# Adaptively normalised transformer block: retention, MLP, forgetting attention, top-two expert mixture

A Trainium2 kernel in Tile, and a series of changes to it. Each change is traced through the code, then its result is given.

The kernel carries 256 tokens of width 1024 through retention, an MLP, forgetting attention and an eight-expert top-two mixture, keeping the residual in `hT` and later in `htok`. `Stream` loads weight items by DMA into `raw` tiles, and each `step` on an item without `use` makes one half: a Scalar copy writes the F32R part `hi` and a Vector subtraction writes the remainder `lo`. `half` pops the oldest made half, refills ahead of use and calls `tick`, which advances the generators in `side`; TensorE then runs the three products of `PASSES`. PSUM tiles come from `bank`, with four slots each for the tags `mm` and `at`. Tile draws the semaphores from the accesses, rings and pools supply the slots, and most of the body is written under `tc.manual_schedule()`.

## The inputs

The reference program's inputs, by name, type and shape:

~~~text
x: float32 [1, 256, 1024]
c: float32 [1, 1024]
ada_w: float32 [2, 1024, 6144]
ada_b: float32 [2, 6144]
norm_g: float32 [2, 2, 1024]
ret_w_in: float32 [1, 1024, 6144]
ret_w_o: float32 [1, 2048, 1024]
kv_ada_w: float32 [1024, 2048]
kv_ada_b: float32 [2048]
kv_norm_g: float32 [1024]
fox_w_kv: float32 [1024, 2048]
fox_w_f: float32 [1024, 16]
fox_b_f: float32 [16]
fox_w_qg: float32 [1, 1024, 2048]
fox_w_o: float32 [1, 1024, 1024]
ffn_w_gate: float32 [1, 1024, 2816]
ffn_w_up: float32 [1, 1024, 2816]
ffn_w_down: float32 [1, 2816, 1024]
router_w: float32 [1, 1024, 8]
router_b: float32 [1, 8]
moe_w_gate: float32 [1, 8, 1024, 3584]
moe_w_up: float32 [1, 8, 1024, 3584]
moe_w_down: float32 [1, 8, 3584, 1024]
final_ada_w: float32 [1024, 2048]
final_ada_b: float32 [2048]
final_norm_g: float32 [1024]
~~~

## The kernel

This version passes the check below. Parts that the changes do not touch are left out, as marked.

~~~python
from contextlib import ExitStack
from functools import partial
import numpy as np
import concourse.bass as bass
import concourse.tile as tile
from concourse import mybir
from concourse._compat import with_exitstack
F32 = mybir.dt.float32
F32R = mybir.dt.float32r
I32 = mybir.dt.int32
AF = mybir.ActivationFunctionType
OP = mybir.AluOpType
AX = mybir.AxisListType
PSUM = bass.MemoryType.PSUM
D, S, KT, TT = 1024, 256, 8, 2
EPS = 1e-6
RH, CHUNK = 4, 64
FH = 16
DFF, NE, DFE = 2816, 8, 3584
NEG = -1e30
def constants():
    f = np.float32
# ... lines 23 to 41 left out
def trunk(ctx: ExitStack, tc: tile.TileContext, x, c, ada_w, ada_b, norm_g, ret_w_in, ret_w_o,
# ... lines 43 to 47 left out
    def pool(name, bufs=1, **kw):
        return tc.tile_pool(name=name, bufs=bufs, reuse_waits="tile", **kw)
# ... lines 50 to 52 left out
    BANKS = {"mm": 4, "at": 4}
    def bank(shape, name="pm", tag="mm"):
        return ps.tile(shape, F32, tag=tag, bufs=BANKS[tag], name=name)
    def row_bcast(src, offset, n):
        return bass.AP(tensor=src.tensor, offset=src.offset + offset, ap=[[0, 128], [1, n]])
    def rearr(src, offset, pitch, kt, n):
        return bass.AP(tensor=src.tensor, offset=src.offset + offset,
                       ap=[[pitch, 128], [128 * pitch, kt], [1, n]])
    class Ring:
        def __init__(self, tag, dtype, n):
            self.tag, self.dtype, self.n = tag, dtype, 0
            self.base, self.more, self.phase = [(wp, n)], [], None
        def extend(self, p, n, phase):
            self.more, self.phase, self.n = [(p, n)], phase, 0
        def size(self, phase):
            return sum(k for _, k in self.slots(phase))
        def slots(self, phase):
            return (self.more if phase is not None and phase == self.phase else []) + self.base
        def tile(self, shape, phase=None):
            slots = self.slots(phase)
            i = self.n % sum(k for _, k in slots)
            self.n += 1
            for p, k in slots:
                if i < k:
                    return p.tile(shape, self.dtype, tag=self.tag, bufs=k, name=self.tag)
                i -= k
    NR, NW = 4, 6
    rawr, hir, lor = Ring("raw", F32, NR), Ring("whi", F32R, NW), Ring("wlo", F32R, NW)
    class Stream:
        def __init__(self):
            self.items, self.loaded, self.used, self.h = [], 0, 0, 0
            self.raws, self.made = {}, []
        def load(self, upto):
            while self.loaded < min(upto, len(self.items)):
                it = self.items[self.loaded]
                raw = rawr.tile(it["shape"], it.get("phase"))
                nc.sync.dma_start(raw, it["src"])
                self.raws[self.loaded] = raw
                self.loaded += 1
        def step(self, later):
            it = self.items[self.used]
            self.load(self.used + rawr.size(it.get("phase")))
            raw = self.raws[self.used]
            if "use" in it:
                later.append(partial(it["use"], raw, self.h))
                self.h = 1 - self.h
                if self.h == 0:
                    self.done()
                return
            _, k, n = it["shape"]
            i = self.h
            if it["by"] == "n":
                part, hs = raw[:, :, i * n // 2:(i + 1) * n // 2], [128, k, n // 2]
            else:
                part, hs = raw[:, i * k // 2:(i + 1) * k // 2, :], [128, k // 2, n]
            if it["native"]:
                self.made.append((part, None))
            else:
                hi = hir.tile(hs, it["phase"])
                act.copy(hi, part)
                lo = lor.tile(hs, it["phase"])
                later.append(partial(vec.tensor_tensor, lo, part, hi.bitcast(F32), op=OP.subtract))
                self.made.append((hi, lo))
            self.h = 1 - i
            if self.h == 0:
                self.done()
        def done(self):
            del self.raws[self.used]
            self.used += 1
        def fill(self, spare=2, steps=3):
            later = []
            while self.used < len(self.items) and steps > 0:
                it = self.items[self.used]
                held = sum(lo is not None for _, lo in self.made)
                if "use" not in it and held >= hir.size(it["phase"]) - spare:
                    break
                self.step(later)
                steps -= 1
            return later
        def half(self, fill=True):
            while not self.made:
                self.start()
            w = self.made.pop(0)
            later = self.fill() if fill else []
            tick()
            for f in later:
                f()
            return w
        def start(self):
            later = []
            self.step(later)
            for f in later:
                f()
    stream = Stream()
    side, queue = [], []
    def tick():
        for g in side[::-1]:
            if next(g, "end") == "end":
                side.remove(g)
        if queue:
            g = queue.pop(0)
            if next(g, "end") != "end":
                side.append(g)
    def flush():
        while side or queue:
            tick()
    def split(hi, lo, src):
        act.copy(hi, src)
        vec.tensor_tensor(lo, src, hi.bitcast(F32), op=OP.subtract)
    p1 = ctx.enter_context(ExitStack())
    np1 = p1.enter_context(pool("np1"))
    rpool = lambda name, bufs=1: pool(name, bufs, side="right")
    order = ctx.enter_context(ExitStack())
    order.enter_context(tc.manual_schedule())
    xin_pool = ctx.enter_context(ExitStack())
    xp = xin_pool.enter_context(rpool("xp"))
    crow = xp.tile([8, 128], F32, name="crow")
    nc.sync.dma_start(crow, c.rearrange("b (k p) -> (b k) p", p=128))
    cm = keep.tile([128, 904], F32, name="cm")
    nc.sync.dma_start(cm[:, :256], misc[:, :256])
    ident, ones, tri, stri, iota = (cm[:, i * 128:(i + 1) * 128] for i in range(5))
    fmask, prio = cm[:, 640:896], cm[:, 896:904]
    xt = xp.tile([128, TT, D], F32, name="xt")
    nc.sync.dma_start(xt, x.rearrange("b (t p) d -> p (b t) d", p=128))
    invd = keep.tile([128, 1], F32, name="invd")
    vec.memset(invd, 1.0 / D)
    epsc = keep.tile([128, 1], F32, name="epsc")
    vec.memset(epsc, EPS)
    csil = keep.tile([128, KT], F32, name="csil")
    vcol = keep.tile([128, 152], F32, name="vcol")
    ng = lambda i: vcol[:, 112 + i * 8:120 + i * 8]
    kvg = vcol[:, 144:152]
    hT = np1.tile([128, KT, S], F32, name="hT")
    wf = keep.tile([128, KT, FH], F32, name="wf")
    bf = keep.tile([128, FH], F32, name="bf")
    rw = keep.tile([128, KT, NE], F32, name="rw")
    rb_ = keep.tile([NE, 1], F32, name="rb_")
    cols, rowp, early_rows = {}, [], []
    def ada_add(acc, raw, kt, kt0=0):
        if kt == kt0:
            vec.tensor_scalar(acc, raw[:, kt % 2, :], csil[:, kt:kt + 1], None, op0=OP.mult)
        else:
            vec.scalar_tensor_tensor(acc, raw[:, kt % 2, :], csil[:, kt:kt + 1], acc, op0=OP.mult, op1=OP.add)
    def ada_acc():
        return np1.tile([128, D], F32, tag="adaacc", bufs=4, name="adaacc")
    def ada_col(acc, key, bias):
        yield
        pc = bank([128, 8], name="pc", tag="at")
        for i in range(8):
            mm(pc[:, i:i + 1], acc[:, i * 128:(i + 1) * 128], ones[:, 0:1], start=True, stop=True)
        yield
        t = keep.tile([128, 8], F32, name=f"ada_{key}")
        vec.tensor_tensor(t, pc, bias, op=OP.add)
        cols[key] = t
    def ada_row(acc, key, off, plus, times):
        t = keep.tile([128, D], F32, name=key)
        off_t = rowp[0].tile([128, D], F32, tag="rowb", name="rowb")
# ... lines 210 to 217 left out
        if times is not None:
            g = rowp[0].tile([128, D], F32, tag="rowb", name="rowg")
# ... lines 220 to 225 left out
    ONPE, EARLY, MID = (0, 2), 5, 4
    def col_sum(m, block, v, start, stop):
        if start and m % 4 == 0:
            pcs.append(bank([128, 4], name="pc", tag="at"))
        mm(pcs[m // 4][:, m % 4:m % 4 + 1], block, v, start=start and m % 4 == 0, stop=stop, skip_group_check=True)
# ... lines 231 to 234 left out
        def use(raw, kt):
            if kt in on_pe:
                for m in range(8):
                    col_sum(m, raw[:, kt % 2, m * 128:(m + 1) * 128], csil[:, kt:kt + 1], kt == on_pe[0], False)
                return
            if name == "sc1" or kt < KT - 2:
                ada_add(acc, raw, kt, 1 if 0 in on_pe else 0)
                return
            sl = slice(kt % 2 * 512, kt % 2 * 512 + 512)
            for k in range(2):
                vec.scalar_tensor_tensor(acc[:, sl], raw[:, k, sl], csil[:, KT - 2 + k:KT - 1 + k], acc[:, sl],
                                         op0=OP.mult, op1=OP.add)
        return [dict(src=rearr(src, off + s * 256 * pitch, pitch, 2, D), shape=[128, 2, D],
                     use=lambda raw, k, s=s: use(raw, 2 * s + k)) for s in range(4)]
    ADA = ("sh1", "sc1", "g1", "sh2", "sc2", "g2")
    def ada_src(l, name):
        i = ADA.index(name)
        return ada_w, l * D * 6 * D + i * D, 6 * D, vcol[:, l * 48 + i * 8:l * 48 + i * 8 + 8]
    kept = []
    def gap():
        if kept:
            g = kept.pop(0)
            next(g)
            next(g)
            queue.insert(0, g)
    def ada_items(src, offset, pitch, finish, keep_back=False, rows=False):
        hold = {}
        def use(raw, kt):
# ... lines 263 to 265 left out
            if kt == KT - 1:
                def late():
                    yield
                    yield
                    yield from finish(hold["acc"])
                if rows and not rowp:
                    early_rows.append(finish(hold["acc"]))
                elif keep_back:
                    kept.append(finish(hold["acc"]))
                else:
                    side.append(late())
        return [dict(src=rearr(src, offset + s * 256 * pitch, pitch, 2, D), shape=[128, 2, D],
                     use=lambda raw, k, s=s: use(raw, 2 * s + k)) for s in range(4)]
    def ada_cols(l, name, keep_back=False):
        src, off, pitch, bias = ada_src(l, name)
        return ada_items(src, off, pitch, lambda acc: ada_col(acc, f"{name}_{l}", bias), keep_back)
    def kv_cols(i, key, keep_back=False):
        return ada_items(kv_ada_w, i * D, 2 * D,
                         lambda acc: ada_col(acc, key, vcol[:, 96 + i * 8:104 + i * 8]), keep_back)
    def rows(src, off, pitch, key, bias, plus, times):
        return ada_items(src, off, pitch, lambda acc: ada_row(acc, key, bias, plus, times), rows=True)
    def gain(key, g, name):
        t = keep.tile([128, KT], F32, name=name)
        vec.scalar_tensor_tensor(t, cols[key], 1.0, g, op0=OP.add, op1=OP.mult)
        return t
    K8, K4, K2 = ([128, KT, 256], "n"), ([128, 4, 512], "k"), ([128, 2, D], "n")
    def want(src, offset, pitch, kind, phase=None, native=False):
        shape, by = kind
        return [dict(src=rearr(src, offset, pitch, shape[1], shape[2]), shape=shape, by=by, phase=phase,
                     native=native)]
    def want4(src, offset, pitch, phase=None):
        return sum((want(src, offset + hf * 512 * pitch, pitch, K4, phase) for hf in range(2)), [])
    def mixed(weights, others, lo, hi):
        res, done = [], 0
        for i, w in enumerate(weights):
            res.append(w)
            upto = min(len(others), max(0, -(-len(others) * (i + 1 - lo) // max(1, hi - lo))))
            res += others[done:upto]
            done = max(done, upto)
        return res + others[done:]
    NJ, EJ = DFF // 256, DFE // 512
    PLAIN = ()
    MORE = (4, 1)
    SPREAD = (3, 74)
    KEEP = (False,)
    wr, wf_, wx = [], [], []
    for h in range(RH):
        wr += want(ret_w_in, h * 256, 6 * D, K8)
        wr += want(ret_w_in, D + h * 256, 6 * D, K8)
# ... lines 315 to 329 left out
    for j in range(4):
        wx += want(fox_w_o, j * 256 * D, D, K2)
    stream.items += first_items("sc1") + first_items("sh1")
    stream.items.insert(7, wr.pop(0))
    stream.items += mixed(
        wr + wf_ + wx,
        ada_cols(0, "g1") + ada_cols(0, "sh2") + ada_cols(0, "sc2") + ada_cols(0, "g2", True)
# ... lines 337 to 342 left out
    for i in range(NE * EJ + 1):
        if i < NE * EJ:
            e, j = divmod(i, EJ)
            stream.items += want4(moe_w_gate, e * D * DFE + j * 512, DFE, "moe")
            stream.items += want4(moe_w_up, e * D * DFE + j * 512, DFE, "moe")
        if i:
            for hf in range(2):
                stream.items += want(moe_w_down, ((i - 1) * 512 + hf * 256) * D, D, K2, "moe",
                                     (i - 1) % EJ in PLAIN)
    def rsqrt(p, v, shape, name):
        iv = p.tile(shape, I32, name=name + "i", tag="rs_i", bufs=2)
        y = p.tile(shape, F32, name=name + "y", tag="rs_y", bufs=2)
        t = p.tile(shape, F32, name=name + "t", tag="rs_t", bufs=2)
# ... lines 356 to 364 left out
    def newton(r, u, v):
        vec.reciprocal(r, v)
        vec.tensor_tensor(u, u, r, op=OP.mult)
        vec.tensor_tensor(u, u, r, op=OP.mult)
        vec.scalar_tensor_tensor(r, u, 1.5, r, op0=OP.add, op1=OP.mult)
    class Norm:
        def __init__(self, p):
            self.p, self.sq, self.n = p, [], 0
            self.st = bank([128, TT], name="st", tag="at")
            self.v = p.tile([128, TT], F32, name="nv")
            act.activation(self.v[:, 0:1], epsc, AF.Sqrt)
        def square(self, kt):
            sq = self.p.tile([128, S], F32, tag="mt", bufs=8, name="sq")
            act.activation(sq, hT[:, kt, :], AF.Square)
            self.sq.append(sq)
        def sum(self, upto=KT):
            while self.n < min(upto, len(self.sq)):
                for t in range(TT):
                    mm(self.st[:, t:t + 1], self.sq[self.n][:, t * 128:(t + 1) * 128], invd,
                       start=(self.n == 0 and t == 0), stop=(self.n == KT - 1), skip_group_check=True)
                self.n += 1
        def finish(self, fillers=(gap, gap)):
# ... lines 387 to 391 left out
            r = p.tile([128, TT], F32, name="nr")
            u = p.tile([128, TT], F32, name="nu")
            vec.tensor_scalar(u, self.st, EPS, -0.5, op0=OP.add, op1=OP.mult)
            newton(r, u, v)
            dg = p.tile([128, TT, 128], F32, name="dg")
            for t in range(TT):
                vec.tensor_scalar(dg[:, t, :], ident, r[:, t:t + 1], None, op0=OP.mult)
            self.rb = bank([128, S], name="rb", tag="at")
            mm(self.rb, ones, dg.rearrange("p t k -> p (t k)"), start=True, stop=True)
            fillers[1]()
        def modulate(self, g, sh, hi, lo=None):
            ts = []
            for kt in range(KT):
                t = self.p.tile([128, S], F32, tag="mt", bufs=8, name="mt")
                ts.append(t)
                vec.scalar_tensor_tensor(t, hT[:, kt, :], g[:, kt:kt + 1], self.rb, op0=OP.mult, op1=OP.mult)
            yield
            for kt, t in enumerate(ts):
                act.activation(hi[:, kt, :], t, AF.Identity, bias=sh[:, kt:kt + 1])
            if lo is not None:
                for kt, t in enumerate(ts):
                    vec.scalar_tensor_tensor(lo[:, kt, :], t, sh[:, kt:kt + 1], hi[:, kt, :].bitcast(F32),
                                             op0=OP.add, op1=OP.subtract)
                    yield
    def run(gen):
        for _ in gen:
            pass
    PASSES = ((0, 0), (1, 0), (0, 1))
    def proj_b(dst, xs, first=False):
        if first:
            w = [stream.half(), stream.half()]
            for i, (a, b) in enumerate(PASSES):
                for kt in range(KT):
                    for j in range(2):
                        mm(dst[:, j, :], w[j][a][:, kt, :], xs[b][:, kt, :], start=(kt + i + j == 0),
                           stop=(i == 2 and kt == KT - 1), skip_group_check=True)
            return
        for j in range(2):
            w = stream.half()
            for i, (a, b) in enumerate(PASSES):
                for kt in range(KT):
                    mm(dst[:, j, :], w[a][:, kt, :], xs[b][:, kt, :],
                       start=(kt == 0 and i == 0), stop=(kt == KT - 1 and i == 2))
    def proj_a(dsts, w, xs, kt0, nk, first, last):
        for t, dst in enumerate(dsts):
            for k in range(nk):
                for i, (a, b) in enumerate(PASSES):
                    mm(dst, xs[b][:, kt0 + k, t * 128:t * 128 + 128], w[a][:, k, :],
                       start=(first and k == 0 and i == 0), stop=(last and k == nk - 1 and i == 2))
    def proj_a4(dsts, xs):
        for i in range(4):
            proj_a(dsts, stream.half(), xs, i * 2, 2, i == 0, i == 3)
    def out_acc(acc, xs, nk, first, last, gcol=None, norm=None):
        for nt in range(KT):
            if nt % 4 == 0:
                w = stream.half(not last or nt == 0)
            for k in range(nk):
                for i, (a, b) in enumerate(PASSES):
                    mm(acc[nt // 2][:, nt % 2, :], w[a][:, k, nt % 4 * 128:nt % 4 * 128 + 128], xs[b][:, k, :],
                       start=(first and nt % 2 == 0 and k == 0 and i == 0),
                       stop=(last and k == nk - 1 and i == 2), skip_group_check=True)
            if last:
                if nt % 2:
                    for m in (nt - 1, nt):
                        vec.scalar_tensor_tensor(hT[:, m, :], acc[m // 2][:, m % 2, :], gcol[:, m:m + 1],
                                                 hT[:, m, :], op0=OP.mult, op1=OP.add)
                        norm.square(m)
                norm.sum(nt - 2)
    def accs():
        return [bank([128, 2, S], name=f"acc{i}") for i in range(4)]
    vrow = xp.tile([128, 2, 128], F32, name="vrow")
# ... lines 463 to 465 left out
    act.dma_start(vrow[96:112, 0, :], kv_ada_b.rearrange("(k p) -> k p", p=128))
    stream.load(NR)
    pv = bank([128, KT], tag="at")
    nc.tensor.transpose(pv, crow, ident[0:8, 0:8])
    act.activation(csil, pv, AF.Silu)
    norm = Norm(np1)
    for kt in range(0, KT, 2):
        px = bank([128, 2, S], name="px")
        for j in range(2):
            for t in range(TT):
                nc.tensor.transpose(px[:, j, t * 128:(t + 1) * 128],
                                    xt[:, t, (kt + j) * 128:(kt + j + 1) * 128], ident)
        act.copy(hT[:, kt:kt + 2, :], px)
        norm.square(kt)
        norm.square(kt + 1)
        norm.sum(kt)
    for _ in range(4):
        stream.start()
    norm.finish()
    pv = bank([128, 152], tag="at")
    nc.tensor.transpose(pv[:, 112:152], vrow[0:40, 1, :], ident[0:40, 0:40])
    nc.tensor.transpose(pv[:, 0:112], vrow[0:112, 0, :], ident[0:112, 0:112])
    act.copy(vcol, pv)
    for _ in range(EARLY):
        stream.start()
    g = ada_col(first["sc1"], "sc1_0", vcol[:, 8:16])
    next(g)
    next(g)
    for _ in range(MID):
# ... lines 495 to 497 left out
    with ExitStack() as st:
        rp = st.enter_context(rpool("rp"))
        ah = rp.tile([128, KT, S], F32R, name="ah")
        al = rp.tile([128, KT, S], F32R, name="al")
        sh = keep.tile([128, KT], F32, name="ada_sh1_0")
# ... lines 503 to 517 left out
        rot = rp.tile([128, 2, S], F32, name="rot")
# ... lines 519 to 521 left out
        def rotary(name, first=False):
            pq = bank([128, 2, S], name="pq")
            proj_b(pq, xs, first)
            t1 = rp.tile([128, 2, S], F32, tag="rt1", name="rt1")
            t2 = rp.tile([128, 2, S], F32, tag="rt2", name="rt2")
            q = rp.tile([128, 2, S], F32, tag=name, bufs=2, name=name)
            vec.tensor_tensor(t1, pq, rot[:, None, 0, :].to_broadcast([128, 2, S]), op=OP.mult)
            vec.tensor_tensor(t2, pq, rot[:, None, 1, :].to_broadcast([128, 2, S]), op=OP.mult)
            vec.tensor_tensor(q[:, 0, :], t1[:, 0, :], t2[:, 1, :], op=OP.subtract)
            vec.tensor_tensor(q[:, 1, :], t1[:, 1, :], t2[:, 0, :], op=OP.add)
            return q
        def token_major(name, fn):
            dst = [bank([128, 512], name="pa") for _ in range(TT)]
            proj_a4(dst, xs)
            o = rp.tile([128, TT, 512], F32, tag=name, bufs=2, name=name)
            for t in range(TT):
                act.activation(o[:, t, :], dst[t], fn)
            return o
        def mix(h, q, k, v, sg, dec):
# ... lines 541 to 545 left out
            sd = rp.tile([128, 384], F32, tag="sd", bufs=1, name="sd")
# ... lines 547 to 553 left out
            mv = rp.tile([128, TT, 2], F32, tag="mv", bufs=2, name="mv")
            for t in range(TT):
                bs = rp.tile([128, 6], F32, tag="bs", bufs=2, name="bs")
                vec.bn_stats(bs, po[t])
                vec.bn_aggr(mv[:, t, :], bs)
            var = rp.tile([128, TT], F32, tag="var", bufs=2, name="var")
# ... lines 560 to 568 left out
            zh = rp.tile([128, 4, S], F32R, tag="zh", bufs=3, name="zh")
            zl = rp.tile([128, 4, S], F32R, tag="zl", bufs=3, name="zl")
# ... lines 571 to 579 left out
        for h in range(RH):
# ... lines 581 to 586 left out
            dec = rp.tile([128, 384], F32, tag="dec", bufs=2, name="dec")
# ... lines 588 to 602 left out
    with ExitStack() as st:
        fp = st.enter_context(rpool("fp"))
        mh = fp.tile([128, KT, S], F32R, name="mh")
        ml = fp.tile([128, KT, S], F32R, name="ml")
# ... lines 607 to 610 left out
        for j in range(NJ + 1):
            if j < NJ:
                pg = bank([128, 2, S], name="pg", tag="at")
                proj_b(pg, xs, j == 0)
                hd = fp.tile([128, 2, S], F32, tag="hd", bufs=2, name="hd")
# ... lines 616 to 619 left out
                hh = fp.tile([128, 2, S], F32R, tag="hh", bufs=2, name="hh")
                hl = fp.tile([128, 2, S], F32R, tag="hl", bufs=2, name="hl")
# ... lines 622 to 630 left out
    with ExitStack() as st:
        xp2 = st.enter_context(rpool("xp2"))
        kh = xp2.tile([128, KT, S], F32R, tag="kh", name="kh")
        kl = xp2.tile([128, KT, S], F32R, tag="kl", name="kl")
        qh = xp2.tile([128, KT, S], F32R, name="qh")
        ql = xp2.tile([128, KT, S], F32R, name="ql")
# ... lines 637 to 642 left out
        Ft = xp2.tile(S3, F32, name="Ft")
        Fh = xp2.tile([FH, S], F32R, name="Fh")
        Fl = xp2.tile([FH, S], F32R, name="Fl")
        nsel = xp2.tile([FH, FH], F32R, name="nsel")
        wfh = xp2.tile([128, KT, FH], F32R, name="wfh")
        wfl = xp2.tile([128, KT, FH], F32R, name="wfl")
        def forget():
# ... lines 650 to 654 left out
            fT = xp2.tile([128, S], F32, tag="fz2", bufs=2, name="fT")[0:FH, :]
# ... lines 656 to 661 left out
            fz, fa, fe, fu, fl, fr = (xp2.tile(S3, F32, name=n) for n in ("fz", "fa", "fe", "fu", "fl", "fr"))
# ... lines 663 to 694 left out
        def early():
            yield from norm.modulate(Gq, cols["sh1_1"], qh, ql)
        kT = xp2.tile([128, KT, S], F32, name="fkT")
        def keys(j):
            pk = bank([128, 2, S], name="pk")
            proj_b(pk, kv, j == 0)
            act.copy(kT[:, 2 * j:2 * j + 2, :], pk)
        def queries(j):
            pk = bank([128, 2, S], name="pk")
            proj_b(pk, xs)
            q = xp2.tile([128, 2, S], F32, tag="fqT", bufs=2, name="fqT")
            act.activation(q, pk, AF.Copy, scale=0.125)
            return q
        def inverse(sg):
            yield
            for n in range(4):
                part = sg[:, n * 128:(n + 1) * 128]
                vec.tensor_scalar(part, part, 1.0, None, op0=OP.add)
                vec.reciprocal(part, part)
                yield
        def out_gates(j):
            pk = bank([128, 2, S], name="pk")
            proj_b(pk, xs)
            sg = xp2.tile([128, 2, S], F32, tag="fsg", bufs=2, name="fsg")
            act.activation(sg, pk, AF.Exp, scale=-1.0)
            sgs[j] = sg
            side.append(inverse(sg.rearrange("p k n -> p (k n)")))
        def values(n):
            dst = [bank([128, 512], name="pv2") for _ in range(TT)]
            proj_a4(dst, kv)
            for t in range(TT):
                act.copy(vv[:, t, n * 512:(n + 1) * 512], dst[t])
        sgs, os_ = {}, {}
        def head(h, q):
# ... lines 729 to 738 left out
            dm = xp2.tile([128, 384], F32, tag="dm", bufs=4, name="dm")
# ... lines 740 to 743 left out
            mx = xp2.tile([128, 2], F32, tag="mx", bufs=4, name="mx")
            vec.tensor_reduce(mx[:, 0:1], dm[:, 0:128], axis=AX.X, op=OP.max, negate=True)
            vec.tensor_reduce(mx[:, 1:2], dm[:, 128:384], axis=AX.X, op=OP.max, negate=True)
            sm = xp2.tile([128, 2], F32, tag="sm", bufs=4, name="sm")
# ... lines 748 to 757 left out
            pts = xp2.tile([128, 384], F32, tag="pts", bufs=2, name="pts")
# ... lines 759 to 763 left out
            vs = slice(h * 64, h * 64 + 64)
            mm(oT[b0:b0 + 64, :], vv[:, 0, vs], pts[:, 0:256], start=True, stop=False, skip_group_check=True)
            mm(oT[b0:b0 + 64, 128:256], vv[:, 1, vs], pts[:, 256:384], start=False, stop=True,
               skip_group_check=True)
            if h % 2:
                z = xp2.tile([128, S], F32, tag="fz2", bufs=2, name="fz2")
                vec.tensor_tensor(z, oT, sgs[j][:, i, :], op=OP.mult)
                act.copy(fzh[:, h // 2, :], z)
                yield
                vec.tensor_tensor(fzl[:, h // 2, :], z, fzh[:, h // 2, :].bitcast(F32), op=OP.subtract)
            yield
        side.append(early())
        keys(0)
        split(wfh, wfl, wf)
        keys(1)
        keys(2)
        side.append(forget())
        keys(3)
        vv = xp2.tile([128, TT, D], F32, name="vv")
        values(0)
        values(1)
        fzh = xp2.tile([128, KT, S], F32R, tag="kh", name="fzh")
        fzl = xp2.tile([128, KT, S], F32R, tag="kl", name="fzl")
# ... lines 787 to 800 left out
    mth = mo.tile([128, TT, D], F32R, name="mth")
    mtl = mo.tile([128, TT, D], F32R, name="mtl")
    htok = mo.tile([128, TT, D], F32, name="htok")
    gates = mo.tile([128, TT, NE], F32, name="gates")
    posm = mo.tile([128, TT, NE], F32, name="posm")
    flag = mo.tile([128, 1], I32, name="flag")
    stream.load(stream.used + rawr.size("moe"))
    with ExitStack() as st:
        rt = st.enter_context(rpool("rt"))
        phts = []
        def turn_h(t):
            for n in range(2):
                pm = bank([128, 4, 128], name="pht")
                for k in range(4):
                    nc.tensor.transpose(pm[:, k, :], hT[:, n * 4 + k, t * 128:(t + 1) * 128], ident)
                phts.append((htok[:, t, n * 512:(n + 1) * 512], pm.rearrange("p k n -> p (k n)")))
        norm.finish([partial(turn_h, 0), partial(turn_h, 1)])
        for dst, src in phts[:2]:
            act.copy(dst, src)
        m32 = rt.tile([128, KT, S], F32, name="m32")
        run(norm.modulate(gain("sc2_1", ng(3), "G11"), cols["sh2_1"], m32))
        for dst, src in phts[2:]:
            act.copy(dst, src)
        pl = bank([NE, S], name="pl", tag="at")
        for kt in range(KT):
            mm(pl, rw[:, kt, :], m32[:, kt, :], start=(kt == 0), stop=(kt == KT - 1))
        lgT = rt.tile([NE, S], F32, name="lgT")
        act.activation(lgT, pl, AF.Identity, bias=rb_)
        for f in stream.fill(0, 1):
            f()
        pms = []
        for t in range(TT):
            for n in range(2):
                pm = bank([128, 4, 128], name="pmt")
                for k in range(4):
                    nc.tensor.transpose(pm[:, k, :], m32[:, n * 4 + k, t * 128:(t + 1) * 128], ident)
                pm = pm.rearrange("p k n -> p (k n)")
                sl = slice(n * 512, (n + 1) * 512)
                act.copy(mth[:, t, sl], pm)
                pms.append((mtl[:, t, sl], pm, mth[:, t, sl].bitcast(F32)))
        sh3 = [128, TT, NE]
        b8 = lambda a: a[:, :, None].to_broadcast(sh3)
        lg = bank(sh3, name="lg", tag="at")
        for t in range(TT):
            nc.tensor.transpose(lg[:, t, :], lgT[:, t * 128:(t + 1) * 128], ident[0:NE, 0:NE])
        prb = prio[:, None, :].to_broadcast(sh3)
        def top(src, name):
            m = mo.tile([128, TT], F32, name=name + "m")
            vec.tensor_reduce(m, src, axis=AX.X, op=OP.max)
            eq = rt.tile(sh3, F32, name=name + "e")
            vec.tensor_tensor(eq, src, b8(m), op=OP.is_equal)
            vec.tensor_tensor(eq, eq, prb, op=OP.mult)
            pm_ = rt.tile([128, TT], F32, name=name + "p")
            vec.tensor_reduce(pm_, eq, axis=AX.X, op=OP.max)
            oh = mo.tile(sh3, F32, name=name + "o")
            vec.tensor_tensor(oh, eq, b8(pm_), op=OP.is_equal)
            return m, oh
        m1, oh1 = top(lg, "t1")
        lg2 = rt.tile(sh3, F32, name="lg2")
        vec.scalar_tensor_tensor(lg2, oh1, -3e38, lg, op0=OP.mult, op1=OP.add)
        m2, oh2 = top(lg2, "t2")
        sel = rt.tile(sh3, F32, name="sel")
        vec.tensor_tensor(sel, oh1, oh2, op=OP.add)
        for o, pm, hi in pms:
            vec.tensor_tensor(o, pm, hi, op=OP.subtract)
        pc = bank([128, 3, NE], name="pcum", tag="at")
        mm(pc[:, 0, :], stri, sel[:, 0, :], start=True, stop=True)
        mm(pc[:, 1, :], ones, sel[:, 0, :], start=True, stop=False)
        mm(pc[:, 1, :], stri, sel[:, 1, :], start=False, stop=True)
        mm(pc[:, 2, :], ones, sel[:, 0, :], start=True, stop=False)
        mm(pc[:, 2, :], ones, sel[:, 1, :], start=False, stop=True)
        vec.scalar_tensor_tensor(posm, pc[:, 0:2, :], 1.0, sel, op0=OP.add, op1=OP.mult)
        vec.tensor_scalar(posm, posm, -1.0, None, op0=OP.add)
        P0 = mo.tile([128, TT, 128], F32R, name="P0")
        for t in range(TT):
            vec.tensor_scalar(P0[:, t, :], iota, posm[:, t, 0:1], None, op0=OP.is_equal)
        for f in stream.fill(0, 4):
            f()
        cmax = rt.tile([128, 1], F32, name="cmax")
        vec.tensor_reduce(cmax, pc[:, 2, :], axis=AX.X, op=OP.max)
        vec.tensor_scalar(cmax, cmax, 128.0, None, op0=OP.is_gt)
        vec.tensor_copy(flag, cmax)
    def weigh():
        e2, g1 = (mo.tile([128, TT], F32, name=n) for n in ("e2", "g1"))
        vec.tensor_tensor(e2, m2, m1, op=OP.subtract)
        yield
        act.activation(e2, e2, AF.Exp)
# ... lines 888 to 891 left out
        t8 = mo.tile(sh3, F32, name="t8")
# ... lines 893 to 898 left out
    with ExitStack() as st:
# ... lines 900 to 904 left out
        gh = ep.tile([128, TT, NE], F32R, name="gh")
        gl = ep.tile([128, TT, NE], F32R, name="gl")
        idr = ep.tile([128, 128], F32R, name="idr")
        act.copy(idr, ident)
        ex = {}
        def gather(e, P=None):
            if P is None:
                P = ep.tile([128, TT, 128], F32R, tag="P", bufs=1, name="P")
                for t in range(TT):
                    vec.tensor_scalar(P[:, t, :], iota, posm[:, t, e:e + 1], None, op0=OP.is_equal)
                yield
            xe = [ep.tile([128, KT, 128], F32R, tag=nm, bufs=2, name=nm) for nm in ("xeh", "xel")]
            ex[e] = d = {"x": xe}
            for i, (src, dst) in enumerate(zip((mth, mtl), xe)):
                for n in range(2):
                    px = bank([128, 4, 128], name="pxe", tag="at")
                    for k in range(4):
                        kt = n * 4 + k
                        for t in range(TT):
                            mm(px[:, k, :], src[:, t, kt * 128:(kt + 1) * 128], P[:, t, :],
                               start=(t == 0), stop=(t == 1))
                    act.copy(dst[:, n * 4:n * 4 + 4, :], px)
                    yield
            if e == 0:
                yield from weigh()
                split(gh, gl, gates)
                yield
            pPT = bank([128, S], name="pPT", tag="at")
            for t in range(TT):
                mm(pPT[:, t * 128:(t + 1) * 128], P[:, t, :], idr, start=True, stop=True)
            d["PT"] = ep.tile([128, S], F32R, tag="PT", bufs=2, name="PT")
            act.copy(d["PT"], pPT)
            yield
            pg = bank([128, 2, NE], name="pgs", tag="at")
            i = 0
            for t in range(TT):
                for g in (gh, gl):
                    mm(pg[:, 0, :], P[:, t, :], g[:, t, :], start=(i == 0), stop=(i == 3))
                    i += 1
            d["gs"] = ep.tile([128, 1], F32, tag="gs", bufs=2, name="gs")
            vec.tensor_copy(d["gs"], pg[:, 0, e:e + 1])
            yield
        def turn(e, j, hd, res):
# ... lines 948 to 951 left out
            if j in PLAIN:
                h32 = ep.tile([128, 4, 128], F32, tag="eh32", bufs=1, name="eh32")
                act.copy(h32, pT)
                res.append(h32)
            else:
                hh = ep.tile([128, 4, 128], F32R, tag="ehh", bufs=2, name="ehh")
                hl = ep.tile([128, 4, 128], F32R, tag="ehl", bufs=2, name="ehl")
# ... lines 959 to 961 left out
        def down(e, j, res):
            if j == 0:
                yd[:] = [bank([128, 512], name="yd", tag="at") for _ in range(2)]
            for hf in range(2):
                for n in range(2):
                    w = stream.half()
                    first, last = j == 0 and hf == 0, j == EJ - 1 and hf == 1
                    if j in PLAIN:
                        for k in range(2):
                            mm(yd[n], res[0][:, hf * 2 + k, :], w[0][:, k, :], start=False, stop=last and k == 1)
                    else:
                        proj_a([yd[n]], w, res, hf * 2, 2, first, last)
            if j < EJ - 1:
                return
            yh = ep.tile([128, D], F32R, tag="yh", name="yh")
            yl = ep.tile([128, D], F32R, tag="yl", name="yl")
            ys = []
            for n in range(2):
                y = ep.tile([128, 512], F32, tag="y", bufs=2, name="y")
                vec.scalar_tensor_tensor(y, yd[n], ex[e]["gs"], g2row[:, n * 512:(n + 1) * 512],
                                         op0=OP.mult, op1=OP.mult)
                ys.append(y)
            for n, y in enumerate(ys):
                split(yh[:, n * 512:(n + 1) * 512], yl[:, n * 512:(n + 1) * 512], y)
            side.append(scatter(ex[e]["PT"], yh, yl))
        def scatter(PT, yh, yl):
            for n in range(2):
                sl = slice(n * 512, (n + 1) * 512)
                for t in range(TT):
                    yield
                    pz = bank([128, 512], name="psc", tag="at")
                    mm(pz, PT[:, t * 128:(t + 1) * 128], yh[:, sl], start=True, stop=False)
                    mm(pz, PT[:, t * 128:(t + 1) * 128], yl[:, sl], start=False, stop=True)
                    vec.tensor_tensor(htok[:, t, sl], htok[:, t, sl], pz, op=OP.add)
        g0 = gather(0, P0)
        for _ in range(4):
            next(g0)
        side.append(g0)
        todo = None
        for e in range(NE):
            for j in range(EJ):
                if j == EJ - 2 and e < NE - 1:
                    side.append(gather(e + 1))
                pgu = []
                for _ in range(2):
                    pd = bank([128, 512], name="pgu")
                    proj_a4([pd], ex[e]["x"])
                    pgu.append(pd)
                    if len(pgu) == 1:
                        hd = ep.tile([128, 512], F32, tag="ehd", bufs=2, name="ehd")
                        act.activation(hd, pd, AF.Silu)
                vec.tensor_tensor(hd, pgu[1], hd, op=OP.mult)
                if todo:
                    down(*todo)
                todo = (e, j, [])
                side.append(turn(e, j, hd, todo[2]))
        flush()
        down(*todo)
# ... lines 1020 to 1022 left out
    with tc.If(rv > 0):
        overflow(tc, pool, bank, rearr, ident, iota, posm, gates, mth, mtl, htok, g2row, pick,
                 moe_w_gate, moe_w_up, moe_w_down)
    with ExitStack() as st:
        fn = st.enter_context(pool("fn"))
        ss, v, r, u = (fn.tile([128, TT], F32, name=n) for n in ("fss", "fv", "fr", "fu"))
        act.activation(v[:, 0:1], epsc, AF.Sqrt)
        os = []
        for t in range(TT):
            sq = fn.tile([128, D], F32, tag="fsq", bufs=2, name="fsq")
            act.activation(sq, htok[:, t, :], AF.Square, accum_out=ss[:, t:t + 1])
            o = fn.tile([128, D], F32, tag="fo", bufs=2, name="fo")
# ... lines 1035 to 1038 left out
        newton(r, u, v)
        for t, o in enumerate(os):
            for n in range(2):
                sl = slice(n * 512, (n + 1) * 512)
# ... lines 1043 to 1045 left out
def overflow(tc, pool, bank, rearr, ident, iota, posm, gates, mth, mtl, htok, g2row, pick,
# ... lines 1047 to 1049 left out
    with ExitStack() as st:
        op = st.enter_context(pool("ov"))
        wv = st.enter_context(pool("ovw", bufs=2))
        with tc.For_i(0, NE, 1) as e:
            pk = op.tile([128, NE], F32, name="o_pk")
            nc.sync.dma_start(pk, pick[bass.ds(e, 1), :, :].rearrange("o p e -> p (o e)"))
            pe = op.tile([128, TT], F32, name="o_pe")
            ge = op.tile([128, TT], F32, name="o_ge")
            sc = op.tile([128, TT, NE], F32, name="o_sc")
# ... lines 1059 to 1062 left out
            P = op.tile([128, TT, 128], F32, name="o_P")
# ... lines 1064 to 1068 left out
            gs = op.tile([128, 1], F32, name="o_gs")
            vec.tensor_copy(gs, pg[:, 0:1])
            PT = op.tile([128, S], F32, name="o_PT")
# ... lines 1072 to 1075 left out
            xe = op.tile([128, KT, 128], F32, name="o_xe")
# ... lines 1077 to 1087 left out
            y = op.tile([128, D], F32, name="o_y")
            vec.memset(y, 0.0)
            for j in range(DFE // 512):
                pgu = []
                for w_ in (moe_w_gate, moe_w_up):
                    pd = bank([128, 512], name="o_pd")
                    for hf in range(2):
                        w = wv.tile([128, 4, 512], F32, tag="w", name="o_w")
# ... lines 1096 to 1102 left out
                sg = op.tile([128, 512], F32, name="o_sg")
# ... lines 1104 to 1108 left out
                hT = op.tile([128, 4, 128], F32, name="o_hT")
                vec.tensor_copy(hT, pT)
                w = wv.tile([128, 4, D], F32, tag="wd", bufs=1, name="o_wd")
# ... lines 1112 to 1126 left out
_INS = ["x", "c", "ada_w", "ada_b", "norm_g", "ret_w_in", "ret_w_o", "kv_ada_w", "kv_ada_b",
# ... lines 1128 to 1130 left out
def kernel(**inputs):
# ... lines 1132 to 1138 left out
    for name, a in data.items():
        a = np.ascontiguousarray(a)
        arrays[f"in_{name}_dram"] = a
        args.append(nc.dram_tensor(f"in_{name}_dram", a.shape, mybir.dt.from_np(a.dtype),
                                   kind="ExternalInput").ap())
    args.append(nc.dram_tensor("out_0_dram", (1, S, D), F32, kind="ExternalOutput").ap())
# ... lines 1145 to 1149 left out
~~~

## The check

Each version is built for the chip and then run in the instruction-level simulator with its race detector on. The run must end, and the outputs must be finite and agree with the reference within bounds. A version can fail by a data race (a PSUM bank conflict among them), a semaphore race, a deadlock, NaN or inf, wrong values, a read of memory that it has not written, or a refusal by the build. The simulator fills memory that was never written with NaN and refuses most reads of bytes that still belong to an earlier tile. Tile gives a tile its slot at its first write; tiles of one tag take their slots in the order in which the code first writes them, while other ready work may be reordered; a deadlock over slots is found when the kernel is built.

## Change 1, to the kernel above

~~~diff
--- before.py
+++ after.py
@@ -438,7 +438,18 @@
                 for i, (a, b) in enumerate(PASSES):
                     mm(dst, xs[b][:, kt0 + k, t * 128:t * 128 + 128], w[a][:, k, :],
                        start=(first and k == 0 and i == 0), stop=(last and k == nk - 1 and i == 2))
-    def proj_a4(dsts, xs):
+    def proj_a4(dsts, xs, between=None):
+        if between:
+            ws = [stream.half(False) for _ in range(4)]
+            for b, passes in enumerate(((0, 1), (0,))):
+                for i, w in enumerate(ws):
+                    for k in range(2):
+                        for a in passes:
+                            mm(dsts[0], xs[b][:, i * 2 + k, :], w[a][:, k, :], start=(i + k + a + b == 0),
+                               stop=(b == 1 and i == 3 and k == 1))
+                if b == 0:
+                    between()
+            return
         for i in range(4):
             proj_a(dsts, stream.half(), xs, i * 2, 2, i == 0, i == 3)
     def out_acc(acc, xs, nk, first, last, gcol=None, norm=None):
@@ -807,6 +818,9 @@
     stream.load(stream.used + rawr.size("moe"))
     with ExitStack() as st:
         rt = st.enter_context(rpool("rt"))
+        strir, onesr = (rt.tile([128, 128], F32R, name=n) for n in ("strir", "onesr"))
+        act.copy(strir, stri)
+        act.copy(onesr, ones)
         phts = []
         def turn_h(t):
             for n in range(2):
@@ -826,8 +840,6 @@
             mm(pl, rw[:, kt, :], m32[:, kt, :], start=(kt == 0), stop=(kt == KT - 1))
         lgT = rt.tile([NE, S], F32, name="lgT")
         act.activation(lgT, pl, AF.Identity, bias=rb_)
-        for f in stream.fill(0, 1):
-            f()
         pms = []
         for t in range(TT):
             for n in range(2):
@@ -859,17 +871,17 @@
         lg2 = rt.tile(sh3, F32, name="lg2")
         vec.scalar_tensor_tensor(lg2, oh1, -3e38, lg, op0=OP.mult, op1=OP.add)
         m2, oh2 = top(lg2, "t2")
-        sel = rt.tile(sh3, F32, name="sel")
+        sel = rt.tile(sh3, F32R, name="sel")
         vec.tensor_tensor(sel, oh1, oh2, op=OP.add)
         for o, pm, hi in pms:
             vec.tensor_tensor(o, pm, hi, op=OP.subtract)
         pc = bank([128, 3, NE], name="pcum", tag="at")
-        mm(pc[:, 0, :], stri, sel[:, 0, :], start=True, stop=True)
-        mm(pc[:, 1, :], ones, sel[:, 0, :], start=True, stop=False)
-        mm(pc[:, 1, :], stri, sel[:, 1, :], start=False, stop=True)
-        mm(pc[:, 2, :], ones, sel[:, 0, :], start=True, stop=False)
-        mm(pc[:, 2, :], ones, sel[:, 1, :], start=False, stop=True)
-        vec.scalar_tensor_tensor(posm, pc[:, 0:2, :], 1.0, sel, op0=OP.add, op1=OP.mult)
+        mm(pc[:, 0, :], strir, sel[:, 0, :], start=True, stop=True)
+        mm(pc[:, 1, :], onesr, sel[:, 0, :], start=True, stop=False)
+        mm(pc[:, 1, :], strir, sel[:, 1, :], start=False, stop=True)
+        mm(pc[:, 2, :], onesr, sel[:, 0, :], start=True, stop=False)
+        mm(pc[:, 2, :], onesr, sel[:, 1, :], start=False, stop=True)
+        vec.scalar_tensor_tensor(posm, pc[:, 0:2, :], 1.0, sel.bitcast(F32), op0=OP.add, op1=OP.mult)
         vec.tensor_scalar(posm, posm, -1.0, None, op0=OP.add)
         P0 = mo.tile([128, TT, 128], F32R, name="P0")
         for t in range(TT):
@@ -994,9 +1006,12 @@
                     mm(pz, PT[:, t * 128:(t + 1) * 128], yl[:, sl], start=False, stop=True)
                     vec.tensor_tensor(htok[:, t, sl], htok[:, t, sl], pz, op=OP.add)
         g0 = gather(0, P0)
-        for _ in range(4):
+        next(g0)
+        next(g0)
+        def between():
             next(g0)
-        side.append(g0)
+            next(g0)
+            side.append(g0)
         todo = None
         for e in range(NE):
             for j in range(EJ):
@@ -1005,7 +1020,8 @@
                 pgu = []
                 for _ in range(2):
                     pd = bank([128, 512], name="pgu")
-                    proj_a4([pd], ex[e]["x"])
+                    proj_a4([pd], ex[e]["x"], between)
+                    between = None
                     pgu.append(pd)
                     if len(pgu) == 1:
                         hd = ep.tile([128, 512], F32, tag="ehd", bufs=2, name="ehd")
~~~

The change gives `proj_a4` a `between` branch for the first expert that splits the gather around its matmuls, drops one `stream.fill(0, 1)`, and runs the position sums in F32R. Two things are to be checked: whether the four halves held in `ws` fit the `hir` and `lor` slots without any write needing a held one, and whether `between` writes all of `xel` before the matmuls read `xs[1]`.

`fill` makes a half only while `held` is below `hir.size(it["phase"])`, call it N, less `spare`, so `made` holds at most N halves. `NW = 6` makes N at least six, and each step writes one `lor` tile beside its `hir` tile. `half(False)` pops one half without `fill`; within it `start` writes a new half only while `made` is empty, when `ws` holds at most three. Halves in `ws` and `made` together stay within N, so no write needs the slot of a half whose matmuls come later.

Given `P0`, `gather` skips its first yield and then yields after each `act.copy(dst[:, n * 4:n * 4 + 4, :], px)`. The two steps before the loop fill `xeh`, and round `b == 0` reads only `xs[0]`. `between()` takes two more steps, which fill both parts of `xel`; round `b == 1` is written after it. `g0` enters `side` only there, so no earlier `tick` moves it.

`sel`, `strir` and `onesr` are all F32R, so every position matmul pairs equal dtypes.

Verdict: it passes the check.

Result: the version passed the check.

## Change 2, on top of change 1

~~~diff
--- before.py
+++ after.py
@@ -440,7 +440,7 @@
                        start=(first and k == 0 and i == 0), stop=(last and k == nk - 1 and i == 2))
     def proj_a4(dsts, xs, between=None):
         if between:
-            ws = [stream.half(False) for _ in range(4)]
+            ws = [stream.half() for _ in range(4)]
             for b, passes in enumerate(((0, 1), (0,))):
                 for i, w in enumerate(ws):
                     for k in range(2):
~~~

The change makes the `between` branch of `proj_a4` take its four weight halves with `stream.half()` in place of `stream.half(False)`. Two things are to be checked: whether every `hir` and `lor` tile written by `fill` while `ws` is collected finds a slot not held by a half whose matmuls come later, and whether the `tick` calls run generators only on data already written.

`half()` pops one half and calls `fill()` with `spare=2`, which refills `made` to N - 2, N being `hir.size("moe")`: six `wp` slots plus any that `extend` added. That spare covers two popped halves. `stream.fill(0, 4)` has stocked `made`, and each call may take three steps, so the third call refills to N - 2 with three halves popped: N + 1 halves for N slots, before any matmul on `ws` is written.

`tick` advances only generators in `side` and `queue`. `g0` joins `side` inside `between()`, so no tick touches `xel` early.

The surplus step's `act.copy(hi, part)` waits for a `whi` slot. The oldest holder, `ws[0]`, is last read in round `b == 1`, which needs `xel`. `xel` is written by `act.copy` calls in `between()`, behind the waiting copy on the Scalar queue, whose written order `tc.manual_schedule()` keeps. Copy waits for slot, slot for matmuls, matmuls for `xel`, `xel` for copy. The stuck copy's raw tile stays unread, so a later `load` finds no `raw` slot either.

Verdict: it deadlocks.

Result: the version deadlocked.

~~~text
DeadlockException: Deadlock detected!
Tile whi_6711 (needed by I-6712, InstTensorCopy from kernel.py::112) is waiting for a slot of tag 'whi' (without tag= or offset=, a tile's tag is its name) of pool 'wp' (bufs=6); all of that tag's slots are held by whi_6314, whi_6354, whi_6393, whi_6652, whi_6657, whi_6660.
Tile raw_6715 (needed by I-6716, InstDMACopy from kernel.py::89) is waiting for a slot of tag 'raw' (without tag= or offset=, a tile's tag is its name) of pool 'wp' (bufs=4); all of that tag's slots are held by raw_6312, raw_6391, raw_6655, raw_6705.
If the tiles on a line above must be live at the same time, raise bufs= for their tag or give some of them another tag.
  line 1161, in kernel: with _tile.TileContext(nc) as tc:
~~~

## Change 3, on top of change 1

~~~diff
--- before.py
+++ after.py
@@ -130,14 +130,18 @@
                 steps -= 1
             return later
         def half(self, fill=True):
+            w = self.pop()
+            self.ahead(2 if fill else None)
+            return w
+        def pop(self):
             while not self.made:
                 self.start()
-            w = self.made.pop(0)
-            later = self.fill() if fill else []
+            return self.made.pop(0)
+        def ahead(self, spare):
+            later = [] if spare is None else self.fill(spare)
             tick()
             for f in later:
                 f()
-            return w
         def start(self):
             later = []
             self.step(later)
@@ -305,6 +309,7 @@
         return res + others[done:]
     NJ, EJ = DFF // 256, DFE // 512
     PLAIN = ()
+    FILL1 = 3
     MORE = (4, 1)
     SPREAD = (3, 74)
     KEEP = (False,)
@@ -440,13 +445,15 @@
                        start=(first and k == 0 and i == 0), stop=(last and k == nk - 1 and i == 2))
     def proj_a4(dsts, xs, between=None):
         if between:
-            ws = [stream.half(False) for _ in range(4)]
+            ws = [stream.pop() for _ in range(4)]
             for b, passes in enumerate(((0, 1), (0,))):
                 for i, w in enumerate(ws):
                     for k in range(2):
                         for a in passes:
                             mm(dsts[0], xs[b][:, i * 2 + k, :], w[a][:, k, :], start=(i + k + a + b == 0),
                                stop=(b == 1 and i == 3 and k == 1))
+                    if b == 1:
+                        stream.ahead(FILL1)
                 if b == 0:
                     between()
             return
@@ -873,7 +880,7 @@
         m2, oh2 = top(lg2, "t2")
         sel = rt.tile(sh3, F32R, name="sel")
         vec.tensor_tensor(sel, oh1, oh2, op=OP.add)
-        for o, pm, hi in pms:
+        for o, pm, hi in pms[:2]:
             vec.tensor_tensor(o, pm, hi, op=OP.subtract)
         pc = bank([128, 3, NE], name="pcum", tag="at")
         mm(pc[:, 0, :], strir, sel[:, 0, :], start=True, stop=True)
@@ -886,6 +893,8 @@
         P0 = mo.tile([128, TT, 128], F32R, name="P0")
         for t in range(TT):
             vec.tensor_scalar(P0[:, t, :], iota, posm[:, t, 0:1], None, op0=OP.is_equal)
+        for o, pm, hi in pms[2:]:
+            vec.tensor_tensor(o, pm, hi, op=OP.subtract)
         for f in stream.fill(0, 4):
             f()
         cmax = rt.tile([128, 1], F32, name="cmax")
~~~

The change splits `half` into `pop` and `ahead`, fills during the second round of the `between` branch, and moves the `pms[2:]` subtractions after `P0`. Two things are to be checked: whether `ahead(FILL1)` keeps halves in `made` plus those still unread in `ws` within the `hir` and `lor` slots, and whether all of `mtl` is written before the gather reads it.

`pop` neither fills nor ticks, and it runs `start` only while `made` is empty, so collecting `ws` keeps popped and waiting halves within N, the value of `hir.size("moe")`. In round `b == 1`, `stream.ahead(FILL1)` stands after the matmuls of `ws[i]`, with 3 - i later entries unread. `fill(3)` stops once `made` holds N - 3. The totals for i = 0 to 3 are bounded by N, N - 1, N - 2 and N - 3, so each new `hir` tile takes a slot whose readers are already written. `w[1]` is read only in round `b == 0`, which leaves `lor` still freer.

`pms` has four entries, ordered by `t` and then `n`. `pms[:2]` writes `mtl[:, 0, :]`; `pms[2:]`, after `P0`, writes `mtl[:, 1, :]`. Between the two loops only `pc` takes a bank, of tag `at`, so nothing there needs the slot of one of the four `mm` banks named `pmt`, which the later subtractions still read. `gather` first reads `mtl` in its third step, inside `between()`, after both loops, and Tile orders those reads behind the writes.

Verdict: it passes the check.

Result: the version passed the check.

## Change 4, to the kernel above

~~~diff
--- before.py
+++ after.py
@@ -826,8 +826,6 @@
             mm(pl, rw[:, kt, :], m32[:, kt, :], start=(kt == 0), stop=(kt == KT - 1))
         lgT = rt.tile([NE, S], F32, name="lgT")
         act.activation(lgT, pl, AF.Identity, bias=rb_)
-        for f in stream.fill(0, 1):
-            f()
         pms = []
         for t in range(TT):
             for n in range(2):
~~~

The change removes the `stream.fill(0, 1)` call that follows the write of `lgT`. Two things are to be checked: whether the later `stream.fill(0, 4)` and the `start` calls in `half` still make every weight half in the order the matmuls consume it, and whether the `rawr`, `hir` and `lor` slots written by those later steps are free when the code reaches them.

`step` takes its item from `self.items[self.used]` and its half from `self.h`, and appends the result to `made`; `half` takes `self.made.pop(0)`. Halves are therefore made and consumed in item order whichever call makes them. Dropping one call moves one step into `stream.fill(0, 4)` or a later `half`, and `half` runs `start` whenever `made` is empty. Each `lo` subtraction is issued by the loop over `later` before the next pop.

For `hir` and `lor`, `fill(0, 4)` makes a half only while `made` holds fewer than `hir.size(it["phase"])` halves. The routing block keeps no popped half, so a new tile follows a half whose matmuls are already written. In the expert loop `proj_a4` keeps one popped half while `fill` leaves a spare of two.

For `rawr`, `load` goes up to `self.used + rawr.size(...)`, so a new raw tile follows an item already counted by `done`. That item's last readers are copies and subtractions, or the operations of its `use`, none of which reads the new tile or waits for it, and the `hir` and `lor` slots that they write come free, so the DMA's wait ends.

Verdict: it passes the check.

Result: the version passed the check.

## Change 5, on top of change 3

~~~diff
--- before.py
+++ after.py
@@ -1015,12 +1015,9 @@
                     mm(pz, PT[:, t * 128:(t + 1) * 128], yl[:, sl], start=False, stop=True)
                     vec.tensor_tensor(htok[:, t, sl], htok[:, t, sl], pz, op=OP.add)
         g0 = gather(0, P0)
-        next(g0)
-        next(g0)
-        def between():
+        for _ in range(4):
             next(g0)
-            next(g0)
-            side.append(g0)
+        side.append(g0)
         todo = None
         for e in range(NE):
             for j in range(EJ):
@@ -1029,8 +1026,7 @@
                 pgu = []
                 for _ in range(2):
                     pd = bank([128, 512], name="pgu")
-                    proj_a4([pd], ex[e]["x"], between)
-                    between = None
+                    proj_a4([pd], ex[e]["x"])
                     pgu.append(pd)
                     if len(pgu) == 1:
                         hd = ep.tile([128, 512], F32, tag="ehd", bufs=2, name="ehd")
~~~

The change runs four steps of `g0` before the expert loop, appends `g0` to `side` there, and calls `proj_a4` without `between`. Two things are to be checked: whether four steps write all of `xeh` and `xel` before the first `proj_a4` reads them, and whether `half` with its fill of spare 2 finds free `hir` and `lor` slots on the ordinary path.

`gather(0, P0)` gets a `P`, so it skips the yield of the `if P is None:` branch. Its loops run over two sources and two values of `n`, with one yield after each `act.copy(dst[:, n * 4:n * 4 + 4, :], px)`. Steps one and two write `xeh[:, 0:4, :]` and `xeh[:, 4:8, :]` from `mth`; steps three and four write the same parts of `xel` from `mtl`. Both loops over `pms` stand earlier, so both t halves of `mtl` are written. The first `proj_a4` follows all four steps, and the first `tick` resumes `g0` after them, at `weigh`.

Without `between`, `proj_a4` calls `stream.half()` and passes the half straight to `proj_a`. `half` pops one, then `ahead(2)` fills `made` to N - 2 at most, N being `hir.size("moe")`. If `stream.fill(0, 4)` had left N halves, the pop leaves N - 1 and `fill` breaks at once. Popped and waiting halves thus stay within N, and every earlier half has its matmuls already written, so `hir` and `lor` writes find slots that come free.

Verdict: it passes the check.

Result: the version passed the check.
